# A change to a kernel

A Trainium2 kernel in raw Bass. Each change is traced through the code before it is run; then its result is given, and at the end why.

## The inputs

From the reference program:

~~~python
D_MODEL = 2048
BATCH = 1
SEQ = 256
DEPTH = 1
MEM_LEN = 256
A_HEADS = 6
A_HEAD_DIM = 128
A_KV_RANK = 256
IDX_HEADS = 16
IDX_DIM = 64
TOPK_MAX = 256
Q_BLOCK = 128
B_HEADS = 12
B_KV_HEADS = 2
B_HEAD_DIM = 64
WINDOW = 128
BAND_BLOCK = 128
C_HEADS = 4
C_HEAD_DIM = 128
NUM_BUCKETS = 32
MAX_DISTANCE = 128
EPS = 1e-6
A_WIDTH = A_HEADS * A_HEAD_DIM
B_WIDTH = B_HEADS * B_HEAD_DIM
B_KV_WIDTH = B_KV_HEADS * B_HEAD_DIM
C_WIDTH = C_HEADS * C_HEAD_DIM
N_BRANCH = 3
IN_SIZES = (A_WIDTH, A_KV_RANK, IDX_HEADS * IDX_DIM, IDX_DIM, IDX_HEADS, A_WIDTH,
            B_WIDTH, B_KV_WIDTH, B_KV_WIDTH, B_WIDTH,
            C_WIDTH, C_WIDTH,
            N_BRANCH * D_MODEL)
IN_COLS = sum(IN_SIZES)
N_META = 16
POOL_WIDTH = D_MODEL // 2
POOL_WINDOWS = (2, 4, 8, 16)
N_POOL_GROUPS = len(POOL_WINDOWS)
POOL_GROUP_DIM = POOL_WIDTH // N_POOL_GROUPS
CONV_WIDTH = D_MODEL // 2
CONV_KERNEL = 31
D_FF = 4 * D_MODEL
IN_COLS_2 = POOL_WIDTH + 2 * CONV_WIDTH + 2 * D_MODEL
def setup_inputs(seed=0):
    out = dict(first_inputs(seed))
    for name, value in second_inputs(seed + 1).items():
        if name != "x":
            out[name + "_2"] = value
    return out
def setup_inputs(seed=0):
    import zlib
    import numpy as np
    out = dict(_drawn_inputs(seed))
    spreads = {}
    factors = {'norm_g': 2.907,
     'kv_norm_g': 8.0,
     'idx_k_ln_g': 4.277,
     'idx_k_ln_b': 7.786,
     'q_norm_a': 8.0,
     'k_norm_a': 8.0,
     'q_norm_b': 8.0,
     'k_norm_b': 8.0,
     'sinks_b': 200.0,
     'mem_norm_g': 8.0,
     'q_norm_c': 8.0,
     'k_norm_c': 8.0,
     'gate_bias': 8.0,
     'b_dw_2': 200.0,
     'conv_ln_b_2': 200.0,
     'meta_2': 6.211,
     'g_pre_mix_2': 8.0,
     'pool_scale_2': 8.0,
     'conv_ln_g_2': 64.0,
     'g_post_mix_2': 8.0,
     'g_pre_mlp_2': 8.0,
     'g_post_mlp_2': 8.0}
    for name, (base, spread) in spreads.items():
        noise = np.random.default_rng([zlib.crc32(name.encode()), seed]).standard_normal(out[name].shape)
        drawn = base * np.exp(spread * noise) if base else spread * noise
        out[name] = __import__('jax').numpy.asarray(drawn.astype(out[name].dtype))
    for name, factor in factors.items():
        out[name] = (out[name] * factor).astype(out[name].dtype)
    return out
~~~

## The kernel

This version passes the check below. Parts that the changes do not touch are left out, as marked.

~~~python
import math
from contextlib import ExitStack
import numpy as np
import concourse.bass as bass
from concourse import mybir
F32 = mybir.dt.float32
F32R = mybir.dt.float32r
ALU = mybir.AluOpType
ACT = mybir.ActivationFunctionType
AX = mybir.AxisListType.X
P = 128
D = 2048
KT = D // P
T = 256
META = 16
TM = T + META
# ... lines 17 to 32 left out
STAGES = 8
COPIES = 16
PAIRS = 4
# ... lines 36 to 50 left out
N0 = sum(n for _, n in ROWS0)
# ... lines 52 to 62 left out
    return [int(np.argmax(b == k)) for k in range(BUCKETS)] + [T]
class Chain:
    def __init__(self, eng, sem):
        self.eng, self.sem, self.n, self.term = eng, sem, 0, 0
    def __call__(self, ins):
        ins.then_inc(self.sem, 1)
        self.n += 1
        self.eng.wait_ge(self.sem, self.n + self.term)
    def put(self, ins):
        ins.then_inc(self.sem, 1)
        self.n += 1
def repeat(eng, count, unroll, body, chain=None, links=0):
    whole = count // unroll
    start = 0
    if whole >= 2:
        n0 = chain.n if chain else 0
        with eng.Fori(0, whole) as i:
            if chain:
                chain.term = i * links
            for u in range(unroll):
                body(i, u)
        if chain:
            assert chain.n - n0 == links, (chain.n - n0, links)
            chain.n, chain.term = n0 + whole * links, 0
        start = whole * unroll
    for s in range(start, count):
# ... lines 89 to 95 stand in the diff
        self.ready, self.rows, self.by_rows = ready, rows, cols == ROW
class Job:
    def __init__(self, steps, parts, unroll, by_tile=0, in_turns=0, sevens=()):
        self.steps, self.parts, self.unroll, self.by_tile, self.sevens = steps, parts, unroll, by_tile, sevens
        self.pieces = [(p, pn, sum(p.slabs[:q]), kt, q == len(p.slabs) - 1) for pn, p in enumerate(parts) for q, kt in enumerate(p.slabs)]
        if in_turns:
            self.pieces.sort(key=lambda piece: (piece[2], piece[1]) if piece[2] < in_turns else (in_turns + piece[1], piece[2]))
        self.kinds = [None] * len(self.pieces)
        if sevens:
            whole = {(pn, k // 2): (p, pn, k, kt, last) for p, pn, k, kt, last in self.pieces}
            listed = []
            for pairs in SEVEN_ORDER:
                if pairs[0] in sevens:
                    (a, b), pair = (whole[pn, pairs[0]] for pn in range(2)), pairs[0]
                    listed += [(a, LEFT), (b, RIGHT), (a, OUTER), (a, INNER)]
                else:
                    listed += [(whole[pn, pair], None) for pn in range(2) for pair in pairs]
            self.pieces, self.kinds = [piece for piece, _ in listed], [kind for _, kind in listed]
        self.ends = {piece[1]: idx for idx, piece in enumerate(self.pieces)}
        self.S = len(self.pieces)
    def place(self, slab0, group0):
        self.slab0, self.group0 = slab0, group0
        return slab0 + self.steps * self.S, group0 + self.steps * len(self.parts)
    def slab(self, i, u, idx):
        n = self.slab0 + u * self.S + idx
        return n + i * (self.unroll * self.S), n
    def group(self, i, u, part):
        g = self.group0 + u * len(self.parts) + part
        last = self.slab0 + u * self.S + self.ends[part]
        return g + i * (self.unroll * len(self.parts)), g % 2, last + i * (self.unroll * self.S)
def build(nc, A, out):
    ctx = ExitStack()
    with ctx:
        ctx.enter_context(nc.sbuf_tensor("arena", [P, 53200], F32))
        BASE = 16512
        def at(name, kb, shape, dt=F32):
# ... lines 132 to 135 left out
        w_high = at("w_high", 32, [P, PAIRS, SLAB, GROUP], F32R)
        w_low = at("w_low", 48, [P, PAIRS, SLAB, GROUP], F32R)
        stage_rows = at("stage_rows", 0, [P, STAGES, 2, ROW])
        high_rows = at("high_rows", 32, [P, PAIRS, 2, ROW], F32R)
        low_rows = at("low_rows", 48, [P, PAIRS, 2, ROW], F32R)
# ... lines 141 to 148 left out
        tmp = at("tmp", 76.5, [P, 2, 2 * TM])
# ... lines 150 to 217 left out
        f_sums = at("f_sums", Z + 32, [P, len(SEVENS), 2, 4, P], F32R)
        f_raw = at("f_raw", 72.25, [P, 4, P])
        z_at = ((Z + 44, Z + 46, Z + 80, Z + 82), (Z + 116, Z + 118, Z + 120, 80.75))
        z_rows = [[at(f"z_rows{step}{b}", kb, [P, ROW]) for b, kb in enumerate(places)] for step, places in enumerate(z_at)]
# ... lines 222 to 242 left out
        issued, high_done, split_done, used, acc_free = sem("issued"), sem("high_done"), sem("split_done"), sem("used"), sem("acc_free")
        act_link, dve_link, pool_link = sem("act_link"), sem("dve_link"), sem("pool_link")
        S = {}
        def s(name):
            if name not in S:
                S[name] = sem(name)
            return S[name]
        starts = bucket_starts()
        A = {n: (v[0] if v.shape[0] == 1 else v) for n, v in A.items()}
# ... lines 252 to 263 left out
        INDEX_AT = {"early": {21: 0, 22: 2, 25: 4, 26: 6, 29: 8, 30: 10}, "late": {0: 12, 1: 14}}
# ... lines 265 to 270 left out
        def unit_table(stage):
            return {name: {at[stage]: UNITS[first + i] for i, at in enumerate(places)} for name, (first, places) in PLACES.items()}
# ... lines 273 to 284 left out
        def rs_col(kind, i=0):
            return rs[:, RS[kind] + i:RS[kind] + i + 1]
        def stages(table, n, lag):
            return table.get(n - lag)
# ... lines 289 to 312 left out
        class Tokens:
            def __init__(self, pair, first):
                self.pair, self.first = pair, first
            def __getitem__(self, at):
                _, k, half, cols = at
                return self.pair[:, k, half, self.first + cols.start:self.first + cols.stop]
# ... lines 319 to 331 left out
        for w, b, slabs, before in (("w_up_a", 0, 3, 0), ("w_up_c", 2, 2, 3), ("w_up_b", 1, 3, 5)):
# ... lines 333 to 343 left out
                                 by_rows(A["w_pool_out_2"], 0, [2] * 4, y_pair, ("y_pair_ready", 0))], 4)),
            ("conv_out", Job(4, [by_rows(A["w_conv_out_2"], 0, [2] * 4, conv_pair, ("conv_ready", 0))], 4)),
            ("w_o_2", Job(4, [by_rows(A["w_o_2"], 0, [2] * 8, m_pair, ("m_ready", 0))], 2, LAST)),
        ]
        for q in range(4):
            def up_part(group):
                return Part(A["w_up_2"], q * D + group * GROUP, full, rhs_of(u2), ("pair_ready", 24))
            if q == 0:
                order.append(("w_up_first", Job(1, [by_rows(A["w_up_2"], 0, [2] * 8, u2, ("pair_ready", 24))], 1)))
            order.append((f"w_up{q}", Job(6, [up_part(2)], 2) if q == 0 else Job(8, [up_part(0)], 2)))
            if q < 3:
                order.append((f"w_down{q}", Job(2, [Part(A["w_down_2"], half * ROW, [2] * 8, None, ("f_ready", 8 * q), cols=ROW, stride=2 * ROW, row0=q * KT, rows=f_pair)
                                                    for half in range(2)], 2, sevens=SEVENS)))
            else:
                order.append((f"w_down{q}", Job(4, [Part(A["w_down_2"], 0, [2] * 8, None, ("f_ready", 8 * q), cols=ROW, stride=ROW, row0=q * KT, rows=f_pair)], 2, LAST)))
        slab0 = group0 = 0
        for name, job in order:
            slab0, group0 = job.place(slab0, group0)
            jobs[name], job.name = job, name
        names = [name for name, _ in order]
        stream_of_slabs = [(job, step, idx) for _, job in order for step in range(job.steps) for idx in range(job.S)]
        SPREAD_AT = (5, 8, 11, 14, 17, 20, 23, 26)
        SUMS_BEFORE = {}
        for name, job in order:
            for step in range(job.steps):
# ... lines 369 to 375 stand in the diff
        def load_slab(sp, job, i, u, idx):
            step = i * job.unroll + u
            n, n_static = job.slab(i, u, idx)
            p, _, k, kt, _ = job.pieces[idx]
            slot = n_static % STAGES
            if job.kinds[idx] in (OUTER, INNER):
                return
            sp.wait_ge(split_done, n + 1)
            sp.sem_inc(issued, 1)
            rows = slice((p.row0 + k) * P, (p.row0 + k + kt) * P)
            src = p.w[rows, bass.ds(p.col0 + step * p.stride, p.cols)] if p.stride else p.w[POOL_ORDER[step], :, :]
            sp.dma_start((stage_rows if p.by_rows else stage)[:, slot, 0:kt, 0:p.cols], src.rearrange("(k p) n -> p k n", p=P)).then_inc(landed[slot], 16)
        def round_high(act, job, i, u, idx):
            n, n_static = job.slab(i, u, idx)
            p, _, k, kt, _ = job.pieces[idx]
            slot, pr = n_static % STAGES, n_static % PAIRS
            act.wait_ge(landed[slot], 16 * (n_static // STAGES + 1) + i * (16 * (job.unroll * job.S // STAGES)))
            if job is jobs["w_up_first"] and idx < 3:
                act.activation(first_high[:, idx], stage_rows[:, slot], ACT.Copy).then_inc(high_done, 1)
                return
            act.wait_ge(used, n + 1)
            src, high = (stage_rows, high_rows) if p.by_rows else (stage, w_high)
            k_from = 1 if job.kinds[idx] == RIGHT else 0
            act.activation(high[:, pr, k_from:kt, 0:p.cols], src[:, slot, k_from:kt, 0:p.cols], ACT.Copy).then_inc(high_done, 1)
        def subtract_low(dve, job, i, u, idx):
            n, n_static = job.slab(i, u, idx)
            p, _, k, kt, _ = job.pieces[idx]
            slot, pr = n_static % STAGES, n_static % PAIRS
            if isinstance(n, int) and n in SUMS_BEFORE:
                weight_sums(dve, *SUMS_BEFORE[n])
            dve.wait_ge(high_done, n + 1)
            if job is jobs["w_up_first"] and idx < 3:
                dve.tensor_tensor(first_low[:, idx], stage_rows[:, slot], first_high[:, idx].bitcast(F32), ALU.subtract).then_inc(split_done, 1)
                return
            src, high, low = (stage_rows, high_rows, low_rows) if p.by_rows else (stage, w_high, w_low)
            k_from = 1 if job.kinds[idx] == RIGHT else 0
            dve.tensor_tensor(low[:, pr, k_from:kt, 0:p.cols], src[:, slot, k_from:kt, 0:p.cols],
                              high[:, pr, k_from:kt, 0:p.cols].bitcast(F32), ALU.subtract).then_inc(split_done, 1)
        def weight_sums(dve, kind, n):
            left, right, outer, inner = (2 * ((n + e) % STAGES) for e in range(4))
            if kind == OUTER:
                slab_landed(dve, n)
                slab_landed(dve, n + 1)
                dve.wait_ge(split_done, n + 2 + 1)
                ends = stage_tiles[:, left:left + 4:3, :] if left < right else stage_tiles[:, right + 1:left + 1:left - right - 1, :]
                dve.tensor_tensor(stage_tiles[:, outer:outer + 2, :], ends,
                                  stage_tiles[:, right:right + 1, :].to_broadcast([P, 2, ROW]), ALU.add).then_inc(landed[(n + 2) % STAGES], 16)
            elif kind == "first_inner":
                slab_landed(dve, n + 2)
                dve.wait_ge(split_done, n + 3 + 1)
                dve.tensor_tensor(stage_tiles[:, inner, :], stage_tiles[:, outer if left < right else outer + 1, :], stage_tiles[:, right + 1, :], ALU.add).then_inc(s("inner_sum"), 1)
            else:
                dve.wait_ge(s("inner_sum"), 1 + sevens_before(n))
                dve.tensor_tensor(stage_tiles[:, inner + 1, :], stage_tiles[:, inner, :], stage_tiles[:, left + 1, :], ALU.add).then_inc(landed[(n + 3) % STAGES], 16)
        def sevens_before(n):
            return sum(1 for at, (kind, _) in SUMS_BEFORE.items() if kind == INNER and at < n)
        def stream(eng, split, name, body=None, chain=None, links=0, beside=None, lead=None, hold=0, at_once=False):
            job = jobs[name]
            tail = -(-PAIRS // job.S)
            def step(i, u, known):
                for idx, (_, part, _, _, last) in enumerate(job.pieces):
                    ahead = u * job.S + idx + PAIRS
                    at = (i * job.unroll + u) * job.S + idx if lead or hold else 0
                    if lead:
                        lead(at)
                    if at_once and last and body:
                        body(i, u, part)
                    if hold and at >= job.steps * job.S - hold:
                        pass
                    elif known:
                        n = job.slab0 + i * job.unroll * job.S + ahead
                        if n < len(stream_of_slabs):
                            j2, s2, idx2 = stream_of_slabs[n]
                            split(eng, j2, s2 // j2.unroll, s2 % j2.unroll, idx2)
                    else:
                        split(eng, job, i, ahead // job.S, ahead % job.S)
                    if last and body and not at_once:
                        body(i, u, part)
                    if beside:
                        beside((i * job.unroll + u) * job.S + idx)
            count = job.steps - tail
            looped = 0 if beside or count // job.unroll < 2 else count // job.unroll * job.unroll
            if looped:
                repeat(eng, looped, job.unroll, lambda i, u: step(i, u, False), chain, links * job.unroll)
            for n in range(looped, job.steps):
                step(n // job.unroll, n % job.unroll, True)
        def by_tile(pe, job, i, u, between):
            pieces = list(enumerate(job.pieces))[-job.by_tile:]
            for t in range(2):
                for idx, (p, part, k0, kt, _) in pieces:
                    n, n_static = job.slab(i, u, idx)
                    pr = n_static % PAIRS
                    _, bank, _ = job.group(i, u, part)
# ... lines 469 to 474 left out
                    for k in range(kt):
                        final = k0 + k == sum(p.slabs) - 1
# ... lines 477 to 481 left out
                    if t == 1:
                        mm.then_inc(used, 1)
# ... lines 484 to 487 left out
        def first_by_tile(pe, job, between):
            g, bank, _ = job.group(0, 0, 0)
            pe.wait_ge(acc_free, g + 1)
            for t in range(2):
                for idx in range(4):
                    n, n_static = job.slab(0, 0, idx)
                    p, _, k0, kt, _ = job.pieces[idx]
# ... lines 495 to 500 left out
                    high_src, low_src = (first_high[:, idx], first_low[:, idx]) if idx < 3 else (high_rows[:, n_static % PAIRS], low_rows[:, n_static % PAIRS])
# ... lines 502 to 506 left out
                    if t == 1:
                        mm.then_inc(used, 1)
                    between(t, idx)
        def multiply(pe, job, i, u, beside=None, between=None, first_slab=None):
            for idx, (p, part, k0, kt, last) in enumerate(job.pieces):
                if job.by_tile and i * job.unroll + u == job.steps - 1 and idx >= job.S - job.by_tile:
                    if idx == job.S - job.by_tile:
# ... lines 514 to 520 left out
                if job.kinds[idx]:
                    seven_products(pe, job, i, u, idx, n)
                    if beside:
                        beside((i * job.unroll + u) * job.S + idx)
                    continue
                g, bank, _ = job.group(i, u, part)
                if k0 == 0:
                    pe.wait_ge(acc_free, g + 1)
                pr = n_static % PAIRS
# ... lines 530 to 535 left out
                for k in range(kt if p.rows else 0):
                    if by_k:
                        by_k(idx, k)
                    first, final = k0 + k == 0, last and k == kt - 1
                    high, low = (v[:, pr, k, 0:p.cols] for v in ((high_rows, low_rows) if p.by_rows else (w_high, w_low)))
                    for t in range(2):
                        bk = acc[:, 2 * bank + t, 0:p.cols]
                        x_high, x_low = (p.rows[:, k0 + k, half, t * P:(t + 1) * P] for half in range(2))
                        pe.matmul(bk, x_high, high, start=first, stop=False)
                        pe.matmul(bk, x_high, low, start=False, stop=False)
                        mm = pe.matmul(bk, x_low, high, start=False, stop=final)
                for j in range(0 if p.rows else p.cols // P):
# ... lines 548 to 550 left out
                    if p.width:
                        for k in range(kt):
                            first, final = k0 + k == 0, last and k == kt - 1
                            a, b = p.rhs(k0 + k if p.stride else 2 * POOL_ORDER[u] + k)
                            dst = bk[:, 0:p.width]
                            pe.matmul(dst, tile(w_high, k), b, start=first, stop=False)
# ... lines 557 to 566 left out
                mm.then_inc(used, 1)
                if beside:
                    beside((i * job.unroll + u) * job.S + idx)
        def seven_products(pe, job, i, u, idx, n):
            p, _, k0, _, _ = job.pieces[idx]
            kind, pr, pair = job.kinds[idx], n % PAIRS, k0 // 2
            turned = 1 if (n - 2) % STAGES == STAGES - 1 else 0
            e, step = SEVENS.index(pair), int(job.name[-1]) * job.steps + i * job.unroll + u
            (_, one, _), (_, two, _) = (job.group(i, u, part) for part in range(2))
            if kind == LEFT:
                pe.wait_ge(s("f_sums_ready"), len(SEVENS) * int(job.name[-1]) + e + 1)
                if e == 0 and step:
                    if step <= 2:
                        pe.wait_ge(s("z_copied"), 4 * step)
                    else:
                        pe.wait_ge(s("z_summed"), 4 * (step - 2))
# ... lines 583 to 586 left out
            products = {LEFT: [(0, x1, aux[:, 0, :], True), (1, x2, acc[:, 2 * one, :], False)],
                        RIGHT: [(1, sums[3], acc[:, 2 * two, :], False)],
                        OUTER: [(turned, sums[1], aux[:, 1, :], True), (1 - turned, sums[0], aux[:, 3, :], True)],
                        INNER: [(0, sums[2], aux[:, 2, :], True), (1, x4, acc[:, 2 * one + 1, :], False)]}[kind]
            for k, (x_high, x_low), bk, own in products:
# ... lines 592 to 594 left out
                mm = pe.matmul(bk, x_low, high, start=False, stop=own and e == len(SEVENS) - 1)
            mm.then_inc(used, 1)
        def group_done(eng, job, i, u, part=0):
            g, bank, last = job.group(i, u, part)
            eng.wait_ge(used, PAIRS + last + 1)
# ... lines 600 to 606 left out
        def _(sp):
# ... lines 608 to 612 left out
            for name in names:
                job = jobs[name]
                if name == "mem_kv":
                    xr = x_of_rows
                    for n in range(job.S):
# ... lines 618 to 627 left out
                        for c, lo, hi in MEM_AFTER.get(n, ()):
# ... lines 629 to 638 left out
                if job.sevens:
                    for step in range(job.steps):
                        for idx in range(job.S):
                            load_slab(sp, job, step // job.unroll, step % job.unroll, idx)
                    continue
                repeat(sp, job.steps, job.unroll, lambda i, u: [load_slab(sp, job, i, u, idx) for idx in range(job.S)])
# ... lines 645 to 650 left out
        def _(pool):
# ... lines 652 to 670 left out
            for r in range(P // COPIES):
                first = r * COPIES
                pool.wait_ge(used, PAIRS + jobs["early"].slab0 + READ_AT + 2 * r)
                pool.dma_start(toep[first:first + COPIES, :, :],
                               bass.AP(bias_dram, P - 1 - first, [[3 * P - 1, COPIES], [3 * P * COPIES, NB], [1, T]])).then_inc(s("toep_in"), 16)
# ... lines 676 to 688 left out
            def gated(first, src, gates, tiles):
                for r in range(tiles // 2):
                    q = first + r
# ... lines 692 to 737 left out
            pool.wait_ge(used, PAIRS + jobs["conv_out"].slab0)
            pool.dma_start(mix_gain[:], A["g_post_mix_2"].partition_broadcast(P)).then_inc(s("gains_in"), 16)
            pool.wait_ge(s("gains_in"), 16)
            pool.wait_ge(used, PAIRS + jobs["w_up3"].slab0)
# ... lines 742 to 749 left out
        def _(act):
            def rounding(name, body=None, beside=None, at_once=False):
                stream(act, round_high, name, body, beside=beside, at_once=at_once)
# ... lines 753 to 762 left out
            def high_unit(pair, gain, q, first):
# ... lines 764 to 794 left out
            def mem_evacuate(step, dst):
                banks, group = group_done(act, jobs["mem_kv"], 0, 0, step)
# ... lines 797 to 799 left out
                act.wait_ge(s("mem_rows"), 2 * step + 2)
# ... lines 801 to 860 left out
            def index_steps(name, n):
                first = stages(INDEX_AT[name], n, 0)
                for h in () if first is None else (first, first + 1):
# ... lines 864 to 867 left out
            def head_steps(name, n):
# ... lines 869 to 881 left out
                for h in stages(LOGITS_AT[name], n, 1) or ():
                    kind, c = HEADS[h]
                    l, _ = logits_of(h)
# ... lines 885 to 944 left out
            def beside_late(name):
                def steps(n):
# ... lines 947 to 955 left out
                    p = SCALE_AT.get(n - 3)
# ... lines 957 to 968 left out
                    r = SILU_AT.get(n)
# ... lines 970 to 979 left out
            def silu(name, first, steps, gates, rounds, n):
                r = {0: 0, 1: 1, 4: 2}.get(n, rounds)
                if r < rounds:
                    if r == 0:
                        act.wait_ge(s("gate_used"), steps)
                    silu_step(first + r, gates, r)
            def gate_groups(name, n0, split_before, beside):
                def body(i, u, part):
# ... lines 988 to 995 left out
                    for t in range(2):
                        act.wait_ge(s("gate_in"), 2 * n + t + 1)
                        act.activation(gate[:, t, 0:ROW], tmp[:, t, 0:ROW], ACT.Sigmoid).then_inc(s("sig_ready"), 1)
# ... lines 999 to 1008 left out
            def merged_high(name, n):
                r = MERGED_AT[name].get(n)
# ... lines 1011 to 1030 left out
            def residual_squares(n):
                r = SQUARES_AT.get(n)
# ... lines 1033 to 1041 left out
            def residual_high(name, n):
                r = RESIDUAL_AT[name].get(n)
# ... lines 1044 to 1062 left out
            def d_high(name, n):
                q = D_AT[name].get(n)
# ... lines 1065 to 1068 left out
                act.activation(d_pair[:, 2 * g:2 * g + 2, 0, :], tmp[:, q % 2, 0:2 * T].rearrange("p (a t) -> p a t", a=2), ACT.Copy).then_inc(s("d_high"), 1)
            rounding("glu_in", glu_body, beside_values)
            rounding("pools", beside=lambda n: d_high("pools", n))
            def layer_norm_steps(n):
# ... lines 1073 to 1078 left out
                q = LN_ACT.get(n - 1)
                if q is not None:
                    conv_high(q)
                q = LN_ACT.get(n)
# ... lines 1083 to 1121 left out
            def mix_high(name, n):
                r = MIXED_AT[name].get(n)
# ... lines 1124 to 1126 left out
            rounding("conv_gates", gate_b_body, lambda n: d_high("conv_gates", n), at_once=True)
# ... lines 1128 to 1134 left out
            def mixed_body(i, u, part):
# ... lines 1136 to 1138 left out
                banks, _ = group_done(act, jobs["w_o_2"], i, u)
# ... lines 1140 to 1146 left out
            def last_mixed(n):
# ... lines 1148 to 1151 left out
                t = {28: 0, 31: 1}.get(n)
# ... lines 1153 to 1160 left out
                _, bank, _ = jobs["w_o_2"].group(1, 1, 0)
# ... lines 1162 to 1187 left out
            def beside_up0(n):
                if n == 0:
                    for q in range(2):
                        high_turned(f_pair, q, q, "f_turned", "f_high")
                square_residual(n)
# ... lines 1193 to 1204 left out
            def copy_z(q):
                job = jobs[f"w_down{q}"]
                inner = max(idx for idx, kind in enumerate(job.kinds) if kind == INNER)
                def beside(n):
                    step, idx = n // job.S, n % job.S
                    for b in {inner: (0, 1), inner + 2: (2, 3)}.get(idx, ()):
                        act.wait_ge(used, PAIRS + job.slab0 + step * job.S + inner + 1)
                        act.activation(z_rows[step][b][:], aux[:, b, :], ACT.Copy).then_inc(s("z_copied"), 1)
                return beside
            for q in range(4):
                rounding(f"w_up{q}", beside=beside_up0 if q == 0 else None)
                rounding(f"w_down{q}", last_down if q == 3 else None, beside=copy_z(q) if q == 0 else None)
        @block.tensor
        def _(pe):
            def products(name, beside=None, between=None, first=None):
                job = jobs[name]
                if beside:
                    for step in range(job.steps):
                        multiply(pe, job, step // job.unroll, step % job.unroll, beside, between, None if step else first)
                    return
                repeat(pe, job.steps, job.unroll, lambda i, u: multiply(pe, job, i, u))
            def keep_running(count, bank):
                for _ in range(count):
                    pe.transpose(aux[:, bank, P:2 * P], ident[:], ident[:])
            pe.sem_inc(used, PAIRS)
# ... lines 1230 to 1232 left out
            def turn_unit(src, q, first):
                if q >= 4:
                    pe.wait_ge(s("pair_ready"), first + q - 3)
# ... lines 1236 to 1256 left out
            products("mem_kv", beside_mem, first=first_products)
            products("ikw")
            def sum_steps(name, n):
                for i in SUM_AT[name].get(n, ()):
# ... lines 1261 to 1289 left out
            def index_steps(name, n):
                first = stages(INDEX_AT[name], n, 0)
                for h in () if first is None else (first, first + 1):
# ... lines 1293 to 1391 left out
            def beside_late(name):
                def steps(n):
# ... lines 1394 to 1396 left out
                    p = SCALE_AT.get(n - 2)
# ... lines 1398 to 1423 left out
            def merged_turn(name, n):
                r = MERGED_AT[name].get(n)
# ... lines 1426 to 1434 left out
            def residual_turn(name, n):
                r = RESIDUAL_AT[name].get(n)
# ... lines 1437 to 1468 left out
            def mix_turn(name, n):
                r = MIXED_AT[name].get(n)
# ... lines 1471 to 1492 left out
            def turn_f(n):
                if n == 0:
                    pe.wait_ge(s("f_rows"), 2)
                    for q in range(2):
                        pe.wait_ge(s("pair_ready"), 24 + q + 5)
                        turn_rows(tmp, q, q, "f_turned")
# ... lines 1499 to 1511 left out
            for q in range(4):
                products(f"w_up{q}", turn_f if q == 0 else None)
                products(f"w_down{q}", lambda n: None)
        @block.vector
        def _(dve):
# ... lines 1517 to 1532 left out
            def chain_var(c, *parts):
                for kind, first, src, inv_d, eps in parts:
                    n = src.shape[-1]
                    link.put(dve.tensor_scalar(rs[:, RS[kind] + first:RS[kind] + first + n], src, inv_d, eps, ALU.mult, ALU.add))
# ... lines 1537 to 1549 left out
            def low_unit(pair, gain, q, first):
                dve.wait_ge(s("pair_high"), 2 * (first + q) + 2)
# ... lines 1552 to 1582 left out
            def splitting(name, body, links=0, beside=None, at_once=False):
                stream(dve, subtract_low, name, body, link, links, beside, at_once=at_once)
# ... lines 1585 to 1617 left out
            splitting("ikw", ikw_body)
# ... lines 1619 to 1621 left out
            def index_steps(name, n):
                first = stages(INDEX_AT[name], n, 0)
                if first == 0:
                    link(dve.memset(score[:], 0.0))
                for h in () if first is None else (first, first + 1):
# ... lines 1627 to 1633 left out
                if first == IDX_HEADS - 2:
                    dve.wait_ge(s("idx_added"), 2 * IDX_HEADS)
            def topk_steps(n):
                r = TOPK_AT.get(n)
# ... lines 1638 to 1686 left out
            def scale_probs(unit):
# ... lines 1688 to 1694 left out
                for h in unit:
                    l, _ = logits_of(h)
# ... lines 1697 to 1777 left out
            def beside_late(name):
                def steps(n):
# ... lines 1780 to 1786 left out
                    p = SCALE_AT.get(n)
# ... lines 1788 to 1811 left out
            splitting("early", fold_into("early", early), beside=beside_early, at_once=True)
            splitting("kv_up", None)
            splitting("late", fold_into("late", late), beside=beside_late("late"))
            splitting("bkv", None, beside=beside_late("bkv"))
            splitting("late2", fold_into("late2", late, 12), beside=beside_late("late2"))
# ... lines 1817 to 1829 left out
            def gated_product(name, n0, beside):
                job = jobs[name]
                def body(i, u, part):
                    banks, _ = group_done(dve, job, i, u, part)
# ... lines 1834 to 1836 left out
                    if part == 0:
# ... lines 1838 to 1840 left out
                        for t in range(2):
                            dve.tensor_tensor(tmp[:, t, 0:ROW], banks[:, t, :], bias_ring[:, n % 2, :], ALU.add).then_inc(s("gate_in"), 1)
# ... lines 1843 to 1859 left out
                splitting(name, body, beside=beside)
# ... lines 1861 to 1864 left out
            def merged_low(name, n):
                r = MERGED_AT[name].get(n - 1)
# ... lines 1867 to 1869 left out
            def beside_up_b(n):
                r = {3: 0, 4: 1, 6: 2}.get(n)
# ... lines 1872 to 1879 left out
            def wo_body(i, u, part):
                banks, _ = group_done(dve, jobs["w_o"], i, u)
# ... lines 1882 to 1889 left out
            def residual_low(name, n):
                r = RESIDUAL_AT[name].get(n if name == "glu_in" else n - 1)
# ... lines 1892 to 1894 left out
            def beside_wo(n):
                merged_low("w_o", n)
                if n == META_AT + 1:
# ... lines 1898 to 1901 left out
                    v = tmp[:, 0, 0:KT * META].rearrange("p (k t) -> p k t", k=KT)
# ... lines 1903 to 1911 left out
            splitting("w_o", wo_body, beside=beside_wo, at_once=True)
# ... lines 1913 to 1926 left out
            def glu_body(i, u, part):
                banks, _ = group_done(dve, jobs["glu_in"], i, u, part)
# ... lines 1929 to 1940 left out
            def pools_body(i, u, part):
                banks, _ = group_done(dve, jobs["pools"], i, u)
# ... lines 1943 to 1948 left out
            def conv_taps(count):
                for _ in range(count):
# ... lines 1951 to 1965 left out
            def d_steps(name, n):
                q = D_AT[name].get(n - 1)
                if q is not None:
                    g = POOL_ORDER[q]
                    dve.wait_ge(s("d_high"), q + 1)
                    dve.tensor_tensor(d_pair[:, 2 * g:2 * g + 2, 1, :], tmp[:, q % 2, 0:2 * T].rearrange("p (a t) -> p a t", a=2),
                                      d_pair[:, 2 * g:2 * g + 2, 0, :].bitcast(F32), ALU.subtract).then_inc(s("d_ready"), 1)
                q = D_AT[name].get(n)
# ... lines 1974 to 1979 left out
                dve.scalar_tensor_tensor(out=tmp[:, q % 2, 0:2 * T].rearrange("p (a t) -> p a t", a=2),
# ... lines 1981 to 2007 left out
            def layer_norm_steps(n):
# ... lines 2009 to 2036 left out
                q = LN_ACT.get(n)
# ... lines 2038 to 2042 left out
                q = LN_ACT.get(n - 1)
# ... lines 2044 to 2049 left out
            splitting("glu_in", glu_body, beside=beside_values)
            splitting("pools", pools_body, beside=beside_pools)
# ... lines 2052 to 2062 left out
            def conv_out_body(i, u, part):
                r = 4 * i + u
                banks, _ = group_done(dve, jobs["conv_out"], i, u)
# ... lines 2066 to 2073 left out
            def mix_low(name, n):
                r = MIXED_AT[name].get(n - 1)
# ... lines 2076 to 2078 left out
            splitting("conv_gates", grp_body, beside=beside_conv_gates)
            splitting("pool_out", gate_a_body, beside=layer_norm_steps)
            splitting("conv_out", conv_out_body, beside=lambda n: mix_low("conv_out", n))
# ... lines 2082 to 2084 left out
            def mixed_body(i, u, part):
# ... lines 2086 to 2088 left out
                banks, _ = group_done(dve, jobs["w_o_2"], i, u)
# ... lines 2090 to 2096 left out
            _, last_bank, _ = jobs["w_o_2"].group(1, 1, 0)
# ... lines 2098 to 2110 left out
            def last_mixed(n):
# ... lines 2112 to 2114 left out
                t = {28: 0, 31: 1}.get(n)
# ... lines 2116 to 2145 left out
                        low_h2(q)
                if n == 0:
                    add_mixed(3, 0)
                    add_mixed(3, 1)
            def first_body(i, u, part):
                banks, _ = group_done(dve, jobs["w_up_first"], i, u)
                for t in range(2):
                    link(dve.tensor_scalar(tmp[:, t, 0:ROW], banks[:, t, :], 0.0, None, ALU.max))
                    dve.tensor_tensor(tmp[:, t, 0:ROW], tmp[:, t, 0:ROW], tmp[:, t, 0:ROW], ALU.mult).then_inc(s("f_rows"), 1)
                dve.sem_inc(acc_free, 1)
            def beside_up0(n):
                if n == 0:
                    for q in range(2):
                        low_turned(f_pair, q, q, "f_high", "f_ready")
            def up_body(name, first=0):
                job = jobs[name]
                def body(i, u, part):
                    banks, _ = group_done(dve, job, i, u, part)
                    g = first + i * job.unroll + u + part
                    u = u + part
                    v = tmp[:, u, 0:2 * T].rearrange("p (a t) -> p a t", a=2)
                    link(fold(dve, v, banks))
                    dve.sem_inc(acc_free, 1)
                    f = tmp[:, u, 0:2 * T]
                    link(dve.scalar_tensor_tensor(out=f, in0=f, scalar=0.0, in1=f, op0=ALU.max, op1=ALU.mult))
# ... lines 2171 to 2179 stand in the diff
                link(dve.tensor_tensor(f_raw[:, 3, :], f[:, 2, :], f_raw[:, 2, :], ALU.subtract))
                link(dve.tensor_copy(f_sums[:, e, 0], f_raw[:]))
                dve.tensor_tensor(f_sums[:, e, 1], f_raw[:], f_sums[:, e, 0].bitcast(F32), ALU.subtract).then_inc(s("f_sums_ready"), 1)
            def down_body(q):
                job = jobs[f"w_down{q}"]
                def body(i, u, part):
                    r = (i * job.unroll + u) * len(job.parts) + part
                    if job.by_tile and r == 3:
                        last_down()
                        return
                    banks, _ = group_done(dve, job, i, u, part)
                    for t in range(2):
                        v = y_rows[:, t, r * ROW:(r + 1) * ROW]
                        if q == 0:
                            dve.tensor_copy(v, banks[:, t, :]).then_inc(s("down"), 1)
                        else:
                            dve.tensor_tensor(v, banks[:, t, :], v, ALU.add).then_inc(s("down"), 1)
                    dve.wait_ge(s("down"), 8 * q + 2 * r + 2)
                    dve.sem_inc(acc_free, 1)
                return body
            def z_spread(step, stage):
                z1, z5, z6, z7 = z_rows[step]
                y11, y21, y12, y22 = (y_rows[:, t, (2 * step + half) * ROW:(2 * step + half + 1) * ROW] for half in range(2) for t in range(2))
                if stage == 0:
                    link(dve.tensor_tensor(y11, y11, z1[:], ALU.add))
                    link(dve.tensor_tensor(z6[:], z1[:], z6[:], ALU.subtract))
                elif stage == 1:
                    link(dve.tensor_tensor(z7[:], z6[:], z7[:], ALU.add))
                    link(dve.tensor_tensor(z6[:], z6[:], z5[:], ALU.add))
                elif stage == 2:
                    link(dve.tensor_tensor(z5[:], z7[:], z5[:], ALU.add))
                    link(dve.tensor_tensor(y12, y12, z6[:], ALU.subtract))
                else:
                    link(dve.tensor_tensor(y21, y21, z7[:], ALU.add))
                    link(dve.tensor_tensor(y22, y22, z5[:], ALU.subtract))
            def sum_z(q):
                job = jobs[f"w_down{q}"]
# ... lines 2217 to 2225 stand in the diff
                                dve.wait_ge(s("z_summed"), 4 * (step + 1))
                        v = z_rows[step][b]
                        dve.tensor_tensor(v[:], aux[:, b, :], v[:], ALU.add).then_inc(s("z_summed"), 1)
                return beside
            def beside_up3(n):
                if n == SPREAD_AT[0]:
                    dve.wait_ge(s("z_summed"), 16)
                if n in SPREAD_AT:
                    z_spread(SPREAD_AT.index(n) // 4, SPREAD_AT.index(n) % 4)
            def last_down():
                dve.wait_ge(s("gains_in"), 32)
                dve.wait_ge(s("row_squared"), 6)
                link(dve.tensor_reduce(out_rest, row_sums[:, :, 0:3], AX, ALU.add))
                link(dve.scalar_tensor_tensor(out=out_rest, in0=out_rest, scalar=1.0 / D, in1=eps_3, op0=ALU.mult, op1=ALU.add))
                _, bank, _ = jobs["w_down3"].group(1, 1, 0)
                cols = slice(3 * ROW, 4 * ROW)
                for t in range(2):
                    if t == 0:
                        dve.wait_ge(s("tile0_done"), 2)
                    else:
                        group_done(dve, jobs["w_down3"], 1, 1)
                    v = y_rows[:, t, cols]
                    dve.tensor_tensor(v, acc[:, 2 * bank + t, :], v, ALU.add).then_inc(s("down"), 1)
                    dve.wait_ge(s("down"), 24 + 7 + t)
                    link.put(dve.tensor_tensor(tmp[:, t, 0:ROW], v, gain_rows[:, cols], ALU.mult))
                    dve.wait_ge(s("row_squared"), 7 + t)
                    dve.tensor_scalar(out_rs[:, t:t + 1], row_sums[:, t, 3:4], 1.0 / D, out_rest[:, t:t + 1], ALU.mult, ALU.add).then_inc(s("chain_var"), 1)
                    dve.wait_ge(s("chain_root"), 11 + t)
                    link(dve.reciprocal(out_rs[:, t:t + 1], out_rs[:, t:t + 1]))
                    for r in range(4):
                        v = y_rows[:, t, r * ROW:(r + 1) * ROW]
                        if r < 3:
                            dve.wait_ge(s("y_scaled"), 2 * r + t + 1)
                        dve.scalar_tensor_tensor(out=v, in0=v if r < 3 else tmp[:, t, 0:ROW], scalar=out_rs[:, t:t + 1],
# ... lines 2260 to 2267 stand in the diff
                    link(dve.tensor_scalar(eps_3, eps_3, 1.0 / D, EPS, ALU.mult, ALU.add))
                    link(dve.scalar_tensor_tensor(out=eps_3, in0=eps_3, scalar=EPS, in1=eps_3, op0=ALU.mult, op1=ALU.mult))
_NAMES = ["x", "mem", "w_in", "w_kv_up", "sinks_b", "w_mem_kv", "w_up_a", "w_up_b", "w_up_c", "gate_bias", "w_o", "meta_2", "w_in_2",
          "w_pool_grp_2", "w_pool_out_2", "w_conv_out_2", "w_o_2", "g_post_mix_2", "w_up_2", "w_down_2", "g_post_mlp_2"]
def by_features(v):
    return np.asarray(v).reshape(-1, P).T
def laid_out(inputs):
    whole = [name for name, _ in ROWS0 + ROWS1]
    columns = [by_features(inputs[name]) for name in whole]
    columns += [np.tile(np.asarray(inputs[name]).reshape(-1), 2)[:, None] for name in HALF_ROWS]
    columns.append(by_features(inputs["w_dw_2"]))
    arrays = {name: inputs[name] for name in _NAMES}
    arrays["params"] = np.concatenate(columns, axis=1)
    arrays["rel_bias_t"] = np.asarray(inputs["rel_bias"]).T
    arrays["mem_t"] = np.asarray(inputs["mem"]).reshape(T, KT, P).transpose(2, 1, 0)
    arrays["meta_t"] = np.asarray(inputs["meta_2"]).reshape(META, KT, P).transpose(2, 1, 0)
    return arrays
def kernel(**inputs):
    import concourse.bacc as bacc
    from concourse.bass_utils import run_bass_kernel_spmd
    nc = bacc.Bacc("TRN2", target_bir_lowering=False, num_devices=1)
    arrays, views = {}, {}
    for name, a in laid_out(inputs).items():
        a = np.ascontiguousarray(a)
        arrays[f"in_{name}"] = a
# ... lines 2293 to 2296 left out
~~~

## The check

Each version is built for the chip and then run in the instruction-level simulator with its race detector on. The run must end, and the outputs must be finite and agree with the reference within bounds. A version can fail by a data race, a semaphore race, a deadlock, NaN or inf, wrong values, a read of memory that it has not written, or a refusal by the build. The simulator fills memory that was never written with NaN and refuses most reads of bytes that still belong to an earlier tile.

## Change 1, to the kernel above

~~~diff
--- before.py
+++ after.py
@@ -89,7 +89,7 @@
         body(s // unroll, s % unroll)
 LEFT, RIGHT, OUTER, INNER = "left", "right", "outer", "inner"
 SEVENS = (2, 4, 6)
-SEVEN_ORDER = ((0,), (2,), (1,), (4,), (3,), (6,), (5, 7))
+SEVEN_ORDER = ((0, 1), (2,), (3,), (4,), (5,), (6,), (7,))
 class Part:
     def __init__(self, w, col0, slabs, rhs, ready=None, width=None, cols=GROUP, stride=GROUP, row0=0, rows=None):
         self.w, self.col0, self.slabs, self.rhs, self.width, self.cols, self.stride, self.row0 = w, col0, slabs, rhs, width, cols, stride, row0
@@ -369,7 +369,7 @@
                 for idx, kind in enumerate(job.kinds):
                     if kind == LEFT:
                         n = job.slab0 + step * job.S + idx
-                        SUMS_BEFORE.update({n - 2: (OUTER, n), n - 1: ("first_inner", n), n: (INNER, n)})
+                        SUMS_BEFORE.update({n - 3: (OUTER, n), n - 2: ("first_inner", n), n - 1: (INNER, n)})
         stage_tiles = stage_rows[:].rearrange("p s k n -> p (s k) n")
         def slab_landed(eng, n):
             eng.wait_ge(landed[n % STAGES], 16 * (n // STAGES + 1))
@@ -2171,9 +2171,16 @@
                     hi, lo = f_pair[:, bass.ds(g * 2, 2), 0, :], f_pair[:, bass.ds(g * 2, 2), 1, :]
                     link(dve.tensor_copy(hi, v))
                     dve.tensor_tensor(lo, v, hi.bitcast(F32), ALU.subtract).then_inc(s("f_ready"), 1)
-                    if name != "w_up3" and g in SEVENS:
-                        feature_sums(int(name[-1]), SEVENS.index(g), f.rearrange("p (b t) -> p b t", b=4))
                 return body
+            def sums_up(q):
+                first = 0 if q else 2
+                def beside(n):
+                    if q == 0:
+                        beside_up0(n)
+                    g = first + n // 4
+                    if n % 4 == 3 and g in SEVENS:
+                        feature_sums(q, SEVENS.index(g), tmp[:, (n // 4) % 2, 0:2 * T].rearrange("p (b t) -> p b t", b=4))
+                return beside
             def feature_sums(q, e, f):
                 link(dve.tensor_tensor(f_raw[:, 0:2, :], f[:, 0:4:3, :], f[:, 1:2, :].to_broadcast([P, 2, P]), ALU.subtract))
                 link(dve.tensor_tensor(f_raw[:, 2, :], f_raw[:, 1, :], f[:, 0, :], ALU.add))
@@ -2217,9 +2224,9 @@
                 inner = max(idx for idx, kind in enumerate(job.kinds) if kind == INNER)
                 def beside(n):
                     step, idx = n // job.S, n % job.S
-                    for b in {inner: (0, 1), inner + 1: (2, 3)}.get(idx, ()):
-                        if idx == inner and b == 0:
-                            dve.wait_ge(used, PAIRS + job.slab0 + n + 1)
+                    for b in {inner + 1: (0, 1), inner + 2: (2, 3)}.get(idx, ()):
+                        if b == 0:
+                            dve.wait_ge(used, PAIRS + job.slab0 + step * job.S + inner + 1)
                             if q == 1:
                                 dve.wait_ge(s("z_copied"), 4 * (step + 1))
                             else:
@@ -2260,8 +2267,8 @@
                                                  in1=h_rows[:, t, r * ROW:(r + 1) * ROW], op0=ALU.mult, op1=ALU.add).then_inc(s("rows_ready"), 1)
             splitting("w_up_first", first_body, beside=beside_first, at_once=True)
             for q in range(4):
-                splitting(f"w_up{q}", up_body(f"w_up{q}", 0 if q else 2), 3, beside=(beside_up0, lambda n: None, lambda n: None, beside_up3)[q])
-                splitting(f"w_down{q}", down_body(q), beside=sum_z(q) if q in (1, 2) else None)
+                splitting(f"w_up{q}", up_body(f"w_up{q}", 0 if q else 2), 3, beside=sums_up(q) if q < 3 else beside_up3, at_once=q < 3)
+                splitting(f"w_down{q}", down_body(q), beside=sum_z(q) if q in (1, 2) else None, at_once=q < 3)
                 if q == 0:
                     dve.wait_ge(s("h2_squared"), 8)
                     link(dve.tensor_reduce(eps_3, sums_3, AX, ALU.add))
~~~

### Trace

1. Hunks in order.
 - `SEVEN_ORDER` changes the slab order of w_down0..2 (slots of `stage_rows`, `ends`, kinds).
 - `SUMS_BEFORE` keys move from n-2, n-1, n to n-3, n-2, n-1, which changes when DVE writes the OUTER and INNER slots and touches `landed`, `split_done`, `inner_sum`.
 - `feature_sums` moves out of `up_body` into the new `sums_up(q)`, reading `tmp` and writing `f_raw`, `f_sums`, with `f_sums_ready`.
 - `sum_z` moves its reads of `aux` to idx inner+1 and inner+2.
 - The final loop passes `sums_up` and `at_once=q < 3`.

2. Slab order. `Job.__init__` gives four pieces for each seven pair and two for each other pair. New list: (0,1) takes idx 0-3, pair 2 takes 4-7, pair 3 takes 8-9, pair 4 takes 10-13, pair 5 takes 14-15, pair 6 takes 16-19, pair 7 takes 20-21. S is 22, as before (2+4+2+4+2+4+4). Pair 7 carries `last`, so `ends` is {0: 20, 1: 21}. Part 0 starts at idx 0 and part 1 at idx 2; both have `k0 == 0`, so each group's start flag and `acc_free` wait come first. Every x4 product of INNER into `acc[:, 2*one+1]` comes after those starts.

3. Slot arithmetic. With L the LEFT slab, left = 2(L%8). When L%8 = 7, left is 14 and right is 0; the slice 1:15:13 gives tiles 1 and 14, and `turned` in `seven_products` tests (n-2)%8 == 7 with n the OUTER slab, which is the same L. The pairing does not depend on where L falls. This closes.

4. OUTER at key L-3. It waits for `landed` of L and L+1 and for `split_done` ≥ L+3. `load_slab` waits `split_done` ≥ n+1 for slot reuse, so the semaphore starts 8 ahead, and L+3 means slab L-6 is split. Before subtract_low of L-3, slabs through L-4 are split, so that holds. Loading L+1 needs slab L-7 split, which is also met. The DMA loads can therefore land; no circular wait arises here. The slot L+2 being written was last read by ACT and DVE for slab L-6, and the DVE split follows ACT's `high_done`. This is ordered.

5. first_inner at key L-2. It waits `landed` of L+2, incremented 16 by OUTER itself, and `split_done` ≥ L+4, meaning slab L-5 split. Splits through L-3 are issued. It adds 1 to `inner_sum`. Met.

6. INNER at key L-1. Lines: `dve.wait_ge(s("inner_sum"), 1 + sevens_before(n))`, with `sevens_before` returning `sum(1 for at, (kind, _) in SUMS_BEFORE.items() if kind == INNER and at < n)`. Question: which n arrives? `subtract_low` calls `weight_sums(dve, *SUMS_BEFORE[n])`, and the stored tuple is (INNER, L), so n is L and not the key.
 - Before the change: the INNER key was L, so `at < L` left out its own entry. For the first seven the wait was 1 + 0 = 1, against one increment.
 - After it: the key is L-1, and L-1 < L holds, so its own entry is counted. With w_down0's slab0 = B, the first L is B+4, the INNER keys are B+3, B+9, B+15 and so on, and the count below B+4 is 1. The wait is for 2.

7. Who can bring `inner_sum` to 2? The only printed increment is in the "first_inner" branch, once per seven. The first came at key B+2. The second is at key B+8 (L = B+10, minus 2), later in the same DVE program. Engine waits are met in program order here, so DVE stands at the wait for key B+3 and never issues B+8's instruction. The table is complete when `subtract_low` runs, since it is filled right after the jobs are placed, ahead of the engine blocks, so the count is not a partial one. A middle trip (L = B+10) would want 3 against 2, and the last 19 against 18, the same offset every time.

8. Is this branch reached? `isinstance(n, int)` needs the known path. w_down slabs B..B+3 are split in the last step of w_up0 with PAIRS = 4 ahead. DVE's w_up0 passes `beside=sums_up(0)`, so `looped` is 0 and every step is known. Slab B+3 is split at w_up0's last piece, after the `at_once` body for g = 7. That body waits only for PE's use of that slab, which was split four pieces earlier, so it is reached.

9. Consequence for the others. Slab B+3 is never split, so `high_done` may advance but `split_done` stops at B+3+8. PE's product on slab B+3 lacks its low part, `used` stops, and SP's later loads, ACT and the output rows stall in turn.

10. Feature sums. `beside` at n%4 == 3 follows the `at_once` body, and g = first + n//4 matches `up_body`'s g. `tmp[:, (n // 4) % 2]` is the body's u. The last write of `tmp` is under `link`, which waits. The next body to write that half is two groups later in DVE order, and `feature_sums` waits on its own reads through `link` apart from its last op, which reads `f_raw`. The wait of LEFT on `f_sums_ready` is met by g = 2, 4, 6, all before the stall. This is sound.

11. sum_z and copy_z. inner is 19, so 20 and 21 lie within S = 22, and the `used` wait for slab 19 is stated. ACT's `inner + 2` is 21. With `at_once`, bodies wait on slabs 20 and 21 already split. No new fault, and none of it comes before the stall.

12. Weighing. Slot order, feature sums and the z moves hold on the printed lines. The shift of the INNER key by one against the unchanged `at < n` makes the wait one too high on every schedule, with DVE waiting on its own later instruction. The forecast is a hang at the first seven of w_down0, ahead of any output.

Verdict before the run: it deadlocks (chance of passing: 3 in 100).

### Result

The version deadlocked.

~~~text
DeadlockException: Deadlock detected!
simulate(): machine quiescent with 29 timeline(s) still parked — deadlock:
  core 0 I-14020: parked on SemWait { wait: SyncWait { sync_type: semaphore, id: 110, ant_name: Some("split_done"), wait_mode: sem_ge_imm, wait_value: Some(495), wait_reg: None }, receive_overhead_ns: 29 }
  core 0 I-1905: parked on SemWait { wait: SyncWait { sync_type: semaphore, id: 110, ant_name: Some("split_done"), wait_mode: sem_ge_imm, wait_value: Some(495), wait_reg: None }, receive_overhead_ns: 0 }
  core 0 I-19361: parked on SemWait { wait: SyncWait { sync_type: semaphore, id: 255, ant_name: Some("inner_sum"), wait_mode: sem_ge_imm, wait_value: Some(2), wait_reg: None }, receive_overhead_ns: 11 }
  core 0 I-2787: parked on SemWait { wait: SyncWait { sync_type: semaphore, id: 111, ant_name: Some("used"), wait_mode: sem_ge_imm, wait_value: Some(683), wait_reg: None }, receive_overhead_ns: 8 }
  core 0 I-5028: parked on SemWait 
~~~

## Trying a fix

Steps 6 and 7 found this: I-19361 is parked on `inner_sum` with wait_value 2, the count inflated by the first seven's own INNER entry. The 495 on `split_done` and 683 on `used` belong to other parked waits. `sevens_before` must compare LEFT slabs, not shifted keys.

~~~diff
--- before.py
+++ after.py
@@ -429,5 +429,5 @@
                 dve.tensor_tensor(stage_tiles[:, inner + 1, :], stage_tiles[:, inner, :], stage_tiles[:, left + 1, :], ALU.add).then_inc(landed[(n + 3) % STAGES], 16)
         def sevens_before(n):
-            return sum(1 for at, (kind, _) in SUMS_BEFORE.items() if kind == INNER and at < n)
+            return sum(1 for kind, first in SUMS_BEFORE.values() if kind == INNER and first < n)
         def stream(eng, split, name, body=None, chain=None, links=0, beside=None, lead=None, hold=0, at_once=False):
             job = jobs[name]
~~~

Each INNER entry stores its LEFT slab, so the strict comparison leaves out its own seven: the waits become 1, 2, 3, up to 18, each met by the preceding "first_inner". The early slot writes, the wrapped slot case and the moved reads of `aux` all run past this point for the first time. Their printed waits look ordered, including across `at_once`; left-out lines, such as the wait on `f_ready`, remain the main risk. Chance of passing: 87 in 100.

The patched version passed the check.

The run confirms that the recount of the INNER wait lets the program end with values in bounds; the patched version was not run on a chip. The patch cures the fault: each wait again asks for its own seven's increment, so no order is added and no part of the change is given up. The left-out `f_ready` wait that the forecast feared held in this run. No hunk was tested alone, and the printed lines show no other count to mend.

## Why change 1 failed

The rule that decides the case is that a wait for more than the increments that can come before it add up to never passes. It follows from the code: the next "first_inner" stands behind the wait in the same DVE program. Before the change the INNER key equalled the stored n, so the strict `at < n` left the seven's own entry out. The Trainium skill's page on debugging hangs lists unsatisfiable semaphore waits as a cause, so a chip would hang too (not run).

The trace in hindsight. The forecast was right. Step 6 decided it, since `weight_sums` receives the stored n and not the key, and step 7 placed the second increment later in the same DVE program. The 8 that step 4 takes as the start of `split_done` and the four slabs per w_up0 group behind steps 8 and 10 rest on left-out lines. The patched version changes only the count and passes, which agrees with steps 3 to 5, 10 and 11 on the slot order, feature sums and z moves, though no run tested these apart.

To carry over. When a change shifts the keys of a table that schedules work, recompute every count that compares those keys with a stored index, and match each wait's value to the sum of the increments that can come before it; of the waiting engine's own increments, only those that stand earlier in its program count.
